# Attention tail: reordered last score, transpose and value steps, with a deeper pool for transposed probabilities and a smaller DMA scratch

A Trainium2 kernel in Tile, reviewed for correctness before it was run.

## The reference

~~~python
import math
import jax, jax.numpy as jnp
from jax import lax
import numpy as np
D_MODEL = 1024
BATCH = 1
SEQ = 256
DEPTH = 2
N_MIXERS = 2
N_HEADS = 16
HEAD_DIM = D_MODEL // N_HEADS
FOX_Q_BLOCK = 128
MOBA_BLOCK = 256
MOBA_TOP_K = 3
MOBA_Q_CHUNK = 32
REL_BUCKETS = 32
REL_MAX_DIST = 128
D_FF = ((8 * D_MODEL // 3 + 255) // 256) * 256
PLE_DIM = 256
RMS_EPS = 1e-6
N_FOX = (DEPTH + 1) // 2
N_MOBA = DEPTH // 2
kernel_name = "hybrid_fox_moba_t5bias_swiglu_ple"
def _rmsnorm(x, g):
    x32 = x.astype(jnp.float32)
    y = x32 * lax.rsqrt(jnp.mean(x32 * x32, axis=-1, keepdims=True) + RMS_EPS)
    return (y * g.astype(jnp.float32)).astype(x.dtype)
def _heads(t):
    b, s, _ = t.shape
    return t.reshape(b, s, N_HEADS, HEAD_DIM).transpose(0, 2, 1, 3)
def _merge_heads(o):
    b, h, s, d = o.shape
    return o.transpose(0, 2, 1, 3).reshape(b, s, h * d)
def _t5_bucket(rel):
    n = jnp.maximum(rel, 0)
    max_exact = REL_BUCKETS // 2
    nf = jnp.maximum(n, 1).astype(jnp.float32)
    large = max_exact + (jnp.log(nf / max_exact) / math.log(REL_MAX_DIST / max_exact)
                         * (REL_BUCKETS - max_exact)).astype(jnp.int32)
    large = jnp.minimum(large, REL_BUCKETS - 1)
    return jnp.where(n < max_exact, n, large)
def _fox_attention(q, k, v, log_f):
    b, h, s, d = q.shape
    nb = s // FOX_Q_BLOCK
    scale = HEAD_DIM ** -0.5
    c = jnp.cumsum(log_f, axis=-1)
    qb = q.reshape(b, h, nb, FOX_Q_BLOCK, d).transpose(2, 0, 1, 3, 4)
    cqb = c.reshape(b, h, nb, FOX_Q_BLOCK).transpose(2, 0, 1, 3)
    key_pos = jnp.arange(s)
    def block(args):
        qblk, cq, j = args
        t = j * FOX_Q_BLOCK + jnp.arange(FOX_Q_BLOCK)
        logits = jnp.einsum('bhqd,bhkd->bhqk', qblk, k).astype(jnp.float32) * scale
        logits = logits + cq[..., None] - c[:, :, None, :]
        logits = jnp.where(key_pos[None, :] <= t[:, None], logits, -jnp.inf)
        probs = jax.nn.softmax(logits, axis=-1).astype(v.dtype)
        return jnp.einsum('bhqk,bhkd->bhqd', probs, v)
    out = lax.map(block, (qb, cqb, jnp.arange(nb)))
    return out.transpose(1, 2, 0, 3, 4).reshape(b, h, s, d)
def _moba_attention(q, k, v, rel_table):
    b, h, s, d = q.shape
    scale = HEAD_DIM ** -0.5
    nblk = -(-s // MOBA_BLOCK)
    pad = nblk * MOBA_BLOCK - s
    kp = jnp.pad(k, ((0, 0), (0, 0), (0, pad), (0, 0)))
    vp = jnp.pad(v, ((0, 0), (0, 0), (0, pad), (0, 0)))
    kb = kp.reshape(b, h, nblk, MOBA_BLOCK, d)
    vb = vp.reshape(b, h, nblk, MOBA_BLOCK, d)
    kmean = jnp.mean(kb.astype(jnp.float32), axis=3).astype(q.dtype)
    n_sel = min(MOBA_TOP_K, nblk)
    n_chunks = s // MOBA_Q_CHUNK
    qc = q.reshape(b, h, n_chunks, MOBA_Q_CHUNK, d).transpose(2, 0, 1, 3, 4)
    table_ht = rel_table.T.astype(jnp.float32)
    bi = jnp.arange(b)[:, None, None, None]
    hi = jnp.arange(h)[None, :, None, None]
    hi5 = jnp.arange(h)[None, :, None, None, None]
    blk_ids = jnp.arange(nblk)
    in_blk = jnp.arange(MOBA_BLOCK)
    def chunk(args):
        qblk, ci = args
        t = ci * MOBA_Q_CHUNK + jnp.arange(MOBA_Q_CHUNK)
        own = (ci * MOBA_Q_CHUNK) // MOBA_BLOCK
        gate = jnp.einsum('bhqd,bhnd->bhqn', qblk, kmean).astype(jnp.float32)
        gate = jnp.where(blk_ids < own, gate, -jnp.inf)
        _, idx = lax.top_k(gate, n_sel)
        sel_valid = idx < own
        kg = kb[bi, hi, idx]
        vg = vb[bi, hi, idx]
        s_g = jnp.einsum('bhqd,bhqnkd->bhqnk', qblk, kg).astype(jnp.float32) * scale
        pos_g = idx[..., None] * MOBA_BLOCK + in_blk
        rel_g = t[None, None, :, None, None] - pos_g
        s_g = s_g + table_ht[hi5, _t5_bucket(rel_g)]
        s_g = jnp.where(sel_valid[..., None], s_g, -jnp.inf)
        ko = lax.dynamic_slice_in_dim(kp, own * MOBA_BLOCK, MOBA_BLOCK, axis=2)
        vo = lax.dynamic_slice_in_dim(vp, own * MOBA_BLOCK, MOBA_BLOCK, axis=2)
        s_o = jnp.einsum('bhqd,bhkd->bhqk', qblk, ko).astype(jnp.float32) * scale
        rel_o = t[:, None] - (own * MOBA_BLOCK + in_blk)[None, :]
        s_o = s_o + table_ht[:, _t5_bucket(rel_o)][None]
        s_o = jnp.where(rel_o >= 0, s_o, -jnp.inf)
        logits = jnp.concatenate(
            [s_g.reshape(b, h, MOBA_Q_CHUNK, n_sel * MOBA_BLOCK), s_o], axis=-1)
        probs = jax.nn.softmax(logits, axis=-1).astype(v.dtype)
        p_g = probs[..., :n_sel * MOBA_BLOCK].reshape(b, h, MOBA_Q_CHUNK, n_sel, MOBA_BLOCK)
        p_o = probs[..., n_sel * MOBA_BLOCK:]
        return (jnp.einsum('bhqnk,bhqnkd->bhqd', p_g, vg)
                + jnp.einsum('bhqk,bhkd->bhqd', p_o, vo))
    out = lax.map(chunk, (qc, jnp.arange(n_chunks)))
    return out.transpose(1, 2, 0, 3, 4).reshape(b, h, s, d)
def setup_inputs(seed: int = 0) -> dict:
    key = jax.random.key(seed)
    ks = jax.random.split(key, 20)
    f32 = jnp.float32
    D, H = D_MODEL, N_HEADS
    res_scale = (2.0 * DEPTH) ** -0.5
    def nrm(k, shape, scale):
        return jax.random.normal(k, shape, f32) * scale
    return {
        "x": nrm(ks[0], (BATCH, SEQ, D), 1.0),
        "p": nrm(ks[1], (DEPTH, BATCH, SEQ, PLE_DIM), 1.0),
        "attn_norm_g": 1.0 + nrm(ks[2], (DEPTH, D), 0.02),
        "fox_w_in": nrm(ks[3], (N_FOX, D, 3 * D + H), D ** -0.5),
        "fox_b_f": 2.0 + nrm(ks[4], (N_FOX, H), 0.5),
        "fox_w_o": nrm(ks[5], (N_FOX, D, D), D ** -0.5 * res_scale),
        "moba_w_in": nrm(ks[6], (N_MOBA, D, 3 * D), D ** -0.5),
        "moba_w_o": nrm(ks[7], (N_MOBA, D, D), D ** -0.5 * res_scale),
        "rel_bias_table": nrm(ks[8], (REL_BUCKETS, H), 0.5),
        "ffn_norm_g": 1.0 + nrm(ks[9], (DEPTH, D), 0.02),
        "ffn_w_in": nrm(ks[10], (DEPTH, D, 2 * D_FF), D ** -0.5),
        "ffn_w_out": nrm(ks[11], (DEPTH, D_FF, D), D_FF ** -0.5 * res_scale),
        "ple_norm_g": 1.0 + nrm(ks[12], (DEPTH, D), 0.02),
        "ple_w_gate": nrm(ks[13], (DEPTH, D, D), D ** -0.5),
        "ple_w_up": nrm(ks[14], (DEPTH, PLE_DIM, D), PLE_DIM ** -0.5 * res_scale),
        "final_norm_g": 1.0 + nrm(ks[15], (D,), 0.02),
    }
def reference(x, p, attn_norm_g, fox_w_in, fox_b_f, fox_w_o, moba_w_in, moba_w_o, rel_bias_table,
              ffn_norm_g, ffn_w_in, ffn_w_out, ple_norm_g, ple_w_gate, ple_w_up, final_norm_g):
    D = D_MODEL
    h = x
    for i in range(DEPTH):
        u = _rmsnorm(h, attn_norm_g[i])
        j = i // N_MIXERS
        if i % N_MIXERS == 0:
            proj = u @ fox_w_in[j]
            q, k, v = _heads(proj[..., :D]), _heads(proj[..., D:2 * D]), _heads(proj[..., 2 * D:3 * D])
            f_logit = proj[..., 3 * D:].astype(jnp.float32) + fox_b_f[j].astype(jnp.float32)
            log_f = jax.nn.log_sigmoid(f_logit).transpose(0, 2, 1)
            o = _fox_attention(q, k, v, log_f)
            h = h + _merge_heads(o) @ fox_w_o[j]
        else:
            proj = u @ moba_w_in[j]
            q, k, v = _heads(proj[..., :D]), _heads(proj[..., D:2 * D]), _heads(proj[..., 2 * D:])
            o = _moba_attention(q, k, v, rel_bias_table)
            h = h + _merge_heads(o) @ moba_w_o[j]
        u = _rmsnorm(h, ffn_norm_g[i])
        gu = u @ ffn_w_in[i]
        h = h + (jax.nn.silu(gu[..., :D_FF]) * gu[..., D_FF:]) @ ffn_w_out[i]
        gate = jax.nn.sigmoid(_rmsnorm(h, ple_norm_g[i]) @ ple_w_gate[i])
        h = h + gate * (p[i] @ ple_w_up[i])
    return _rmsnorm(h, final_norm_g)
_drawn_inputs = setup_inputs
def setup_inputs(seed=0):
    import zlib
    import numpy as np
    out = dict(_drawn_inputs(seed))
    spreads = {}
    factors = {'attn_norm_g': 7.763, 'ffn_norm_g': 5.152, 'ple_norm_g': 8.0, 'final_norm_g': 2.865}
    for name, (base, spread) in spreads.items():
        noise = np.random.default_rng([zlib.crc32(name.encode()), seed]).standard_normal(out[name].shape)
        drawn = base * np.exp(spread * noise) if base else spread * noise
        out[name] = __import__('jax').numpy.asarray(drawn.astype(out[name].dtype))
    for name, factor in factors.items():
        out[name] = (out[name] * factor).astype(out[name].dtype)
    return out
~~~

## The kernel before

This version passed the check below.

Parts that the change does not touch are left out, as marked.

~~~python
import math
from contextlib import ExitStack, contextmanager, nullcontext
import numpy as np
import concourse.bass as bass
import concourse.tile as tile
from concourse import mybir
from concourse._compat import with_exitstack
F32 = mybir.dt.float32
F32R = mybir.dt.float32r
AF = mybir.ActivationFunctionType
ALU = mybir.AluOpType
P = 128
S = 256
D = 1024
KT = D // P
H = 16
DH = 64
NP = H // 2
DFF = 2816
FT = DFF // P
DP = 256
EPS = 1e-6
BUCKETS = 32
MAX_DIST = 128
BIG = 1e30
HW = 1024
HC = 512
NCHUNK = 54
WARM = 8
RAW = 6
RVW = 384
LINE = 64
APART = 16
FURTHER = 8
ENTRY = (0, 1)
PARTS = ((None, 0), (None, 1), (None, 2), (None, 3), (0, 4), (1, 4), (0, 6), (1, 6))
KICK = ((2, 3), (2, 3))
LOOSE = ((4,), (1, 4))
GAP = LINE - FURTHER
WW = HW + GAP
AHEAD = 48
GX = 64 + S
CON = 9 * LINE
@with_exitstack
def trunk(ctx: ExitStack, tc: tile.TileContext, xg, wx, xr, pt, w, cst, gf, rel, hot, rvm, out):
    nc = tc.nc
    one = ctx.enter_context(tc.tile_pool(name="one", bufs=1))
    work = ctx.enter_context(tc.tile_pool(name="work", bufs=2))
    tiny = ctx.enter_context(tc.tile_pool(name="tiny", bufs=2))
    ps = ctx.enter_context(tc.tile_pool(name="ps", bufs=8, space=bass.MemoryType.PSUM))
    dram = ctx.enter_context(tc.tile_pool(name="dram", bufs=1, space=bass.MemoryType.DRAM))
    def bank(name):
        return ps.tile([P, 512], F32, tag="bank", name=name)
# ... lines 54 to 56 left out
    def mm3(o, a, b, start, stop):
        (ah, al), (bh, bl) = a, b
        mm(o, ah, bh, start=start, stop=False, skip_group_check=True)
        mm(o, ah, bl, start=False, stop=False, skip_group_check=True)
        return mm(o, al, bh, start=False, stop=stop, skip_group_check=True)
    first_line = one.tile([P, 32], F32, name="first_line")
    ones = first_line[:, 0:1]
# ... lines 64 to 71 left out
    h = one.tile([P, KT, S], F32, name="h")
    gx = one.tile([P, GX], F32, name="gx")
    nc.scalar.dma_start(gx[:, 0:GX - P], xg[:, 0:GX - P])
    gn = gx[:, 0:7 * KT].rearrange("p (n k) -> p n k", k=KT)
    hw = work.tile([P, 3, S + HW], F32, tag="bias", bufs=1, name="hw")
# ... lines 77 to 79 left out
    def half(at=0, entry=0):
        i = state["next"]
        state["next"] += 1
        if i not in (1, 2):
            raw = work.tile([P, HW + LINE], F32, tag="raw", bufs=RAW, name=f"raw{i}")
        ht, lt = (work.tile([P, HW + 2 * LINE], F32R, tag=n, bufs=6, name=f"{n}{i}") for n in ("whi", "wlo"))
# ... lines 86 to 97 left out
        for c in cs:
# ... lines 99 to 101 left out
            else:
                queue = nc.scalar if i == 0 and c.start else nc.sync
                state["row"] = queue.dma_start(raw[:, c], w[max(i - 2, 0)][:, c])
                if i + c.start == 0:
                    nc.sync.dma_start(gx[:, GX - P:], xg[:, GX - P:])
        if i == 0:
            with tc.issue_after(state["row"].ins):
                table(AF.Exp)
        for c in cs:
            if i < 3 and c.start == 0:
                nc.vector.tensor_copy(hi[:, c], raw[:, c])
                with tc.issue_after(state["hi0"].ins) if i else nullcontext():
                    got, low = nm.block(i, hx[i], 1 if i else 2)
            elif i == 0:
                with tc.issue_after(got.ins):
                    state["hi0"] = nc.scalar.activation(hi[:, c], raw[:, c], AF.Copy)
            else:
                state["hi"] = state[f"hi{i}"] = nc.scalar.activation(hi[:, c], raw[:, c], AF.Copy)
            with tc.issue_after(low.ins) if i == 0 else nullcontext():
                nc.vector.tensor_tensor(lo[:, c], raw[:, c], f32(hi[:, c]), op=ALU.subtract)
        return hi, lo
# ... lines 123 to 125 left out
    def gapped(first=0):
        i = state["next"]
        state["next"] += 1
        raw = work.tile([P, HW + LINE], F32, tag="raw", bufs=RAW, name=f"raw{i}")
        at = slice(APART + FURTHER, APART + FURTHER + WW)
        ht, lt = (work.tile([P, HW + 2 * LINE], F32R, tag=n, bufs=6, name=f"{n}{i}")[:, at] for n in ("whi", "wlo"))
# ... lines 132 to 136 left out
    class Norm:
        def __init__(self, n):
            self.n = n
            self.both = work.tile([P, KT, 2, S], F32R, tag="act", name=f"g{n}")
            self.hi, self.lo = self.both[:, :, 0], self.both[:, :, 1]
            self.sum = work.tile([P, 2, S], F32, tag="row", name=f"sum{n}")
            self.parts = [self.sum]
        def block(self, m, src, parts=1):
# ... lines 145 to 148 left out
            for c in cs:
                low = nc.vector.scalar_tensor_tensor(self.lo[:, m, c], src[:, c], g, f32(self.hi[:, m, c]),
                                                     op0=ALU.mult, op1=ALU.subtract)
            return got, low
        def square(self, b, *src):
            if b:
                self.parts.append(work.tile([P, 2, S], F32, tag="t2k", bufs=3, name=f"sq{self.n}_{b}"))
# ... lines 156 to 169 left out
        def root(self):
# ... lines 171 to 177 left out
            ms = tiny.tile([P, 2], F32, tag="ms", name=f"ms{n}")
            nc.vector.tensor_scalar(ms, self.pr[:, S:S + 2], 1.0 / D, EPS, op0=ALU.mult, op1=ALU.add)
            self.col = tiny.tile([P, 2], F32, tag="col", name=f"col{n}")
            return nc.gpsimd.tensor_tensor(self.col, ms, nhalf, op=ALU.pow)
        def spread(self, scale=1.0):
# ... lines 183 to 186 left out
            self.row = work.tile([P, 2, S], F32, tag="row", name=f"row{n}")
# ... lines 188 to 196 left out
    con = one.tile([P, CON], F32, name="con")
# ... lines 198 to 202 left out
    sel = tiny.tile([P, H], F32R, bufs=1, name="sel")
    nc.gpsimd.tensor_copy(sel, sel32)
    rl = tiny.tile([2 * BUCKETS, H], F32, bufs=1, name="rl")
    rr = tiny.tile([2 * BUCKETS, P], F32R, bufs=1, name="rr")
    ht = work.tile([2 * BUCKETS, RVW], F32, tag="e", bufs=4, name="ht")
    hot2 = work.tile([2 * BUCKETS, RVW], F32R, tag="e", bufs=4, name="hot2")
    rm = work.tile([H, RVW], F32, tag="e", bufs=4, name="rm")
    nhalf = tiny.tile([P, 2], F32, bufs=1, name="nhalf")
    nc.gpsimd.memset(nhalf, -0.5)
    zero = one.tile([P, S], F32, name="zero")
    nc.gpsimd.memset(zero, 0.0)
    v = one.tile([P, 2, D], F32, name="v")
# ... lines 215 to 220 left out
    def pair_unit(bks, c, wt, x, ts=(0, 1), mid=None):
        for kk in range(2):
# ... lines 223 to 225 left out
            for t in ts:
                tokens(bks[t], x(k), t, [w[:, kk * HC:(kk + 1) * HC] for w in wt], k == 0, k == KT - 1)
    def cross(bks, wt, ks, x, start, stop, turn=False):
        hi, lo = wt
        n = len(hi) // len(ks)
# ... lines 231 to 249 left out
    def fox_bias(nm):
        wg = work.tile([P, KT, 2 * H], F32, tag="sg", name="wg")
        nc.gpsimd.memset(wg[:, :, H:], 0.0)
        nc.vector.tensor_tensor(wg[:, :, 0:H], wf32, gn[:, 0, :].unsqueeze(2).to_broadcast([P, KT, H]), op=ALU.mult)
        add4 = work.tile([P, 2 * S], F32, tag="fp", bufs=4, name="add4")[:, 0:P]
# ... lines 255 to 259 left out
        quarters = work.tile([P, S], F32, tag="sg", name="quarters")
# ... lines 261 to 265 left out
        def rest():
            f = work.tile([P, S], F32, tag="sg", name="f")
            nc.vector.tensor_tensor(f, pf[0][:, :S], nm.row[:, 1], op=ALU.mult)
            nc.vector.tensor_scalar(f, f, bfs, None, op0=ALU.add)
            a = work.tile([P, S], F32, tag="sg", name="fabs")
            nc.scalar.activation(a, f, AF.Abs)
            nc.scalar.activation(a, a, AF.Exp, scale=-1.0)
            state["hi"] = nc.scalar.activation(a, a, AF.Ln, bias=1.0)
            nc.vector.scalar_tensor_tensor(f, f, 0.0, a, op0=ALU.min, op1=ALU.subtract)
            cum = one.tile([P, S], F32, name="cum")
            state["sum"] = nc.vector.tensor_tensor_scan(cum, f, zero, 0.0, ALU.add, ALU.add)
            c = one.tile([P, 3 * P], F32R, name="c")
# ... lines 278 to 282 left out
            def add(i, sp):
                d = slice(i % 2 * DH, i % 2 * DH + DH)
                return mm(sp[:, 0:3 * P], sel[d, i:i + 1].to_broadcast([DH, P]), c[d], start=True, stop=False,
                          skip_group_check=True)
            return (lambda i: (mask[:, P:], mask)), add
        rest.gather = gather
        return rest
    def table_parts():
        r8 = rl.unsqueeze(1).to_broadcast([2 * BUCKETS, P // H, H])
        rr8 = rr.rearrange("p (r h) -> p r h", h=H)
        nc.gpsimd.tensor_copy(rr8, r8)
        low = slice(BUCKETS, 2 * BUCKETS)
        nc.gpsimd.tensor_tensor(rr8[low], r8[low], f32(rr8[low]), op=ALU.subtract)
        nc.gpsimd.tensor_copy(hot2, ht)
    def moba_bias():
        pb = bank("pb")
        mm(pb[:, :RVW], rr, hot2, start=True, stop=True)
        rv = work.tile([H, RVW], F32, tag="e", bufs=4, name="rv")
        nc.vector.scalar_tensor_tensor(rv, pb[:H, :RVW], -1.0, rm, op0=ALU.mult, op1=ALU.add)
        d1 = dram.tile([H, RVW], F32, name="d1")
        nc.sync.dma_start(d1, rv)
        d2 = [dram.tile([P, 4, RVW], F32, name=f"d2_{g}") for g in range(4)]
# ... lines 305 to 308 left out
        def load(g):
            if g == 0:
                bias.append(work.tile([P, H, 2 * P], F32, tag="bias", bufs=1, name="bias1"))
# ... lines 312 to 325 left out
    def attention(layer, nm, mid, early, nf):
        vb = [bank(f"v{layer}_{b}") for b in range(4)]
        rest, ahead = None, []
        for c in range(4):
            wt = [early.pop(0) if early else half() for _ in range(2)]
            for kk in range(2):
# ... lines 332 to 339 left out
                if k == KT - 2:
                    with tc.issue_after(got.ins), tc.issue_after(state["hi"].ins):
                        nm.spread(-0.125)
                        if layer == 0:
                            rest.gather()
                    if layer == 0:
                        bias, add = rest()
                        with tc.issue_after(state["hi"].ins), tc.issue_after(state["sum"].ins):
                            ahead.append(blocks())
            if layer == 0 and c == 1:
                with tc.issue_after(state["hi3"].ins):
                    nm.square(0, hx[0], hx[1])
                    nm.square(1, hx[2], hx[3])
                with tc.issue_after(state["hi5"].ins):
                    nm.square(2, hr[:, 1:3])
                    nm.square(3, hr[:, 3:5])
                nm.total()
                rest = mid(nm)
            if layer == 0 and c == 2:
                ahead += [blocks(ENTRY), blocks()]
                with tc.issue_after(nm.root().ins):
                    small()
                ahead.append(blocks())
            if layer == 1:
                moba[1](c)
            if layer == 1 and c == 2:
                nm.root()
        if layer == 1:
            bias, add = mid(nm)()
        for t in range(2):
            for hf in range(2):
                col = nm.col[:, t:t + 1]
                with tc.issue_after(state["hi"].ins):
                    nc.scalar.activation(v[:, t, hf * HC:(hf + 1) * HC], vb[2 * t + hf], AF.Copy, scale=col)
        o = work.tile([P, NP, 2, S], F32R, tag="act", name=f"o{layer}")
        oh, ol = o[:, :, 0], o[:, :, 1]
        qk = {}
        pq = {}
        marks = {}
        @contextmanager
        def held(j):
            with ExitStack() as stack:
                for got in marks.get(j, ()):
                    stack.enter_context(tc.issue_after(got.ins))
                yield
        def project(j, a):
            with held(j - 2):
                if ahead:
                    hi, lo = ahead.pop(0)
                elif j > 2 and (j % 2 == 0 or layer and j == 5) and a == 0 or layer and j == 4:
                    hi, lo = gapped()
                else:
                    hi, lo = blocks(ENTRY if (layer or j) and j in (0, 2) and a == 0 else ())
            if a == 0:
                pq[j] = bank(f"pq{layer}_{j}")
            bk = pq[j]
            for k in range(KT):
                mm3(bk[:, a * S:(a + 1) * S], (hi[k], lo[k]), nm.k(k),
                    start=(k == 0), stop=(k == KT - 1))
            if a == 0:
                return
            del pq[j]
            far = fresh[:]
            fresh.clear()
            for x in far[:1]:
                scaled(*x)
            t = work.tile([P, 2, S], F32, tag="qkt", bufs=3, name=f"qkt{layer}_{j}")
            got = nc.vector.tensor_tensor(t.rearrange("p a s -> p (a s)"), bk,
                                          nm.row.rearrange("p a s -> p (a s)"), op=ALU.mult)
            marks["t"] = marks.get(j - 1, (got,))[0], got
            th = work.tile([P, 3 * P], F32R, tag="qkh", bufs=3, name=f"qkh{layer}_{j}")
            tl = work.tile([P, 3 * P], F32R, tag="qkl", bufs=3, name=f"qkl{layer}_{j}")
            src = t.rearrange("p a s -> p (a s)")[:, P:]
            first = nc.scalar.activation(th, src, AF.Copy)
            with tc.issue_after(got.ins):
                got = nc.vector.tensor_tensor(tl, src, f32(th), op=ALU.subtract)
            marks[j] = first, got
            qk[j] = t, th, tl
            for x in far[1:]:
                with tc.issue_after(first.ins):
                    scaled(*x)
            for x in far:
                with tc.issue_after(got.ins):
                    turn(*x[:2])
        def scores(*js, then=()):
            rows = [slice(s * DH, (s + 1) * DH) for s in range(2)]
            heads = [(2 * j + s, d, qk[j], bank(f"sp{layer}_{2 * j + s}")) for j in js for s, d in enumerate(rows)]
            if add:
                for i, _, _, sp in heads:
                    add(i, sp)
            for _, d, (t, _, _), sp in heads:
                mm(sp[:, 0:P], t[d, 0, 0:P], t[d, 1, 0:P], start=add is None, stop=True, skip_group_check=True)
            for n, (q, k) in enumerate(((1, 1), (1, 2), (2, 1))):
                for _, d, t, sp in heads:
                    got = mm(sp[:, P:3 * P], t[q][d, 0:P], t[k][d, P:], start=False, stop=n == 2,
                             skip_group_check=True)
            if then:
                with tc.issue_after(got.ins):
                    got = values(*then)
            sl = (slice(0, P), slice(P, 3 * P))
            for n, j in enumerate(js):
                del qk[j]
                e = work.tile([P, 2, 3 * P], F32, tag="e", bufs=4, name=f"e{layer}_{j}")
                mn = tiny.tile([P, 2, 2, 2], F32, tag="mn", bufs=4, name=f"mn{layer}_{j}")
                for s in range(2):
                    i, _, _, sp = heads[2 * n + s]
                    for q, b in enumerate(bias(i)):
                        marks["low"] = nc.vector.tensor_tensor_reduce(e[:, s, sl[q]], sp[:, sl[q]], b, 1.0, 3.0e38,
                                                                      ALU.add, ALU.min, mn[:, 0, s, q:q + 1])
                for s in range(2):
                    for q in range(2):
                        nc.scalar.activation(e[:, s, sl[q]], e[:, s, sl[q]], AF.Exp, scale=-1.0,
                                                    bias=mn[:, 0, s, q:q + 1], accum_out=mn[:, 1, s, q:q + 1])
                if j < NP - 3:
                    fresh.append((j, e, mn))
                else:
                    scaled(j, e, mn)
                    fresh.append((j, e))
            return got
        fresh = []
        def inverse(j, mn):
            rc = tiny.tile([P, 2, 2], F32, tag="rc", bufs=4, name=f"rc{layer}_{j}")
            nc.vector.reciprocal(rc, mn[:, 1])
            return rc
        def scaled(j, e, mn):
            rc = inverse(j, mn)
            for s in range(2):
                for q, c in enumerate((slice(0, P), slice(P, 3 * P))):
                    marks["e"] = nc.scalar.activation(e[:, s, c], e[:, s, c], AF.Copy, scale=rc[:, s, q:q + 1])
        def turn(j, e):
            t = work.tile([P, 4, 3, 2, 32], F32, tag="e", bufs=4, name=f"turn{layer}_{j}")
            for s in range(2):
                got = nc.vector.transpose(t[:, :, :, s].rearrange("p c b x -> p b c x"),
                                          e[:, s].rearrange("p (b y c) -> p b c y", b=3, c=4))
            p = work.tile([P, 4, 3, 2, 32], F32, tag="pt", bufs=3, name=f"pt{layer}_{j}")
            for a in range(4):
                queue = nc.sync if j > 4 and a % 2 else nc.gpsimd
                queue.dma_start(p[:, a].rearrange("p b s x -> p (b s x)"),
                                t[32 * a:32 * a + 32].rearrange("p c b s x -> p (c b s x)"))
            for s in range(2):
                pts[2 * j + s] = p[:, :, :, s].rearrange("p a b x -> p b a x")
            return got
        pts = {}
        def values(*js):
            pos = [bank(f"po{layer}_{j}") for j in js]
            heads = [(slice(s * DH, (s + 1) * DH), slice((2 * j + s) * DH, (2 * j + s + 1) * DH), pts.pop(2 * j + s), po)
                     for j, po in zip(js, pos) for s in range(2)]
            for d, c, t, po in heads:
                mm(po[d, :S], v[:, 0, c], t[:, 0:2], start=True, stop=False, skip_group_check=True)
            for d, c, t, po in heads:
                got = mm(po[d, P:S], v[:, 1, c], t[:, 2], start=False, stop=True, skip_group_check=True)
            for j, po in zip(js, pos):
                marks["o"] = split(oh[:, j], ol[:, j], po[:, :S])
            return got
        for j in range(0, NP, 2):
            for i in (j, j + 1):
                project(i, 0)
                project(i, 1)
            if layer + j == 0:
                moba.extend(moba_bias())
            if j == 4:
                values(0)
            got = scores(*range(max(j - 1, 0), min(j + 1, NP - 1)), then=(1, 2, 3) if j == 6 else ())
        wb = [[bank(f"wo{layer}_{hf}_{b}") for b in range(2)] for hf in range(2)]
        ready = {}
        def fetch(n, after):
            with held(after):
                ready[n] = gapped() if n in KICK[layer] else blocks(ENTRY if n in LOOSE[layer] else ())
        def wo(n, after):
            hf, k = PARTS[n]
            if n not in ready:
                fetch(n, after)
            bks, ks = (wb[0] + wb[1], (k,)) if hf is None else (wb[hf], (k, k + 1))
            return cross(bks, ready.pop(n), ks, lambda k: (oh[:, k], ol[:, k]), 0, KT - 1, k == 6)
        def behind(ins, after, *parts):
            with tc.issue_after(ins.ins):
                for a in parts:
                    got = wo(a, after)
            return got
        got = behind(got, 6, 0)
        marks["mid"] = marks[7][0], marks["low"]
        fetch(1, "t")
        fetch(2, "mid")
        with tc.issue_after(state["lo"].ins):
            turn(*fresh.pop(0))
            marks[-6] = marks["e"], turn(*fresh.pop(0))
        with tc.issue_after(got.ins):
            end = scores(NP - 1, then=(4,))
            marks["third"] = marks["o"]
        turn(*fresh.pop(0))
        got = behind(end, "t", 1)
        got = behind(got, "mid", 2)
        got = behind(got, -6, 3)
        with tc.issue_after(got.ins):
            got = values(5, 6, 7)
        got = behind(got, "third", 4)
        behind(got, "third", 5, 6)
        state["o"] = marks["o"]
        for hf in range(2):
            if hf:
                wo(7, "third")
            for b in range(2):
                residual(2 * hf + b, wb[hf][b], None if layer else hx)
                nf.take(2 * hf + b)
    def ffn(layer, nm, filler, np_):
        acc = []
        prod = {}
        def up(fs):
            bks = {f: bank(f"gu{layer}_{f}") for f in fs}
            def step(f, a, wt, k, start):
                mm3(bks[f][:, a * S:(a + 1) * S], (wt[0][k], wt[1][k]), nm.k(k), start, k == KT - 1)
            if fs[0] == 0:
                with ExitStack() as stack:
                    for got in state["o"]:
                        stack.enter_context(tc.issue_after(got.ins))
                    wts = {f: tuple(gapped(6 + a) if f == 0 else blocks() for a in range(2)) for f in fs}
                for k in range(KT):
                    if k == 6:
                        nm.root()
                        table(AF.Silu, nm.col[:, 0:1])
                    for f in fs:
                        for a in range(2):
                            step(f, a, wts[f][a], k, k == 0 and a == 0)
                return fs, bks
            for a in range(2):
                if fs[0] == 2 and a:
                    wt = blocks(ENTRY)
                else:
                    wt = gapped() if a == 0 and fs[0] % 2 == 0 and fs[0] > 2 else blocks()
                for k in range(KT):
                    step(fs[0], a, wt, k, k == 0)
                if fs[0] == 2 and a == 0:
                    nm.spread()
                    gated(*early)
            gated(fs, bks)
        def gated(fs, bks):
            for f in fs:
                t = work.tile([P, 2, S], F32, tag="t2k", bufs=3, name=f"gut{layer}_{f}")
                nc.vector.tensor_tensor(t.rearrange("p a s -> p (a s)"), bks[f],
                                        nm.row.rearrange("p a s -> p (a s)"), op=ALU.mult)
                sg = work.tile([P, S], F32, tag="sg", name=f"sg{layer}_{f}")
                nc.scalar.activation(sg, t[:, 0], AF.Silu)
                nc.vector.tensor_tensor(sg, sg, t[:, 1], op=ALU.mult)
                both = work.tile([P, 2, S], F32R, tag="fp", bufs=4, name=f"fp{layer}_{f}")
                split(both[:, 0], both[:, 1], sg)
                prod[f] = both[:, 0], both[:, 1]
        def down(f, wt):
            cross(acc[0] + acc[1], wt, (f,), lambda k: prod[k], 0, FT - 1)
        def last(f, hf):
            cross(acc[hf], blocks(), (f, f + 1), lambda k: prod[k], 0, FT - 1, f == FT - 2)
        early = up([0, 1])
        acc.extend([bank(f"fo{layer}_{hf}_{b}") for b in range(2)] for hf in range(2))
        for f in range(2, FT, 2):
            up([f])
            up([f + 1])
            if layer == 0 and 4 <= f < 12:
                with tc.issue_after(state["row"].ins):
                    moba[0](f // 2 - 2)
            if f == FT - 6:
                pp = filler()
            if f < FT - 2:
                down(f - 2, blocks())
                down(f - 1, blocks())
        last(FT - 4, 0)
        filler(pp)
        last(FT - 2, 0)
        for hf in range(2):
            if hf:
                last(FT - 4, 1)
                last(FT - 2, 1)
            for b in range(2):
                residual(2 * hf + b, acc[hf][b])
                np_.take(2 * hf + b)
    def ple_in(layer):
        p32 = work.tile([P, 2, S], F32, tag="t2k", bufs=3, name=f"p32_{layer}")
        nc.sync.dma_start(p32, pt[:, layer])
        phi = work.tile([P, 2, S], F32R, tag="e", bufs=4, name=f"phi{layer}")
        plo = work.tile([P, 2, S], F32R, tag="e", bufs=4, name=f"plo{layer}")
        split(phi, plo, p32)
        return phi, plo
    def ple_up(layer, pp):
        phi, plo = pp
        bks = [bank(f"pu{layer}_{b}") for b in range(4)]
        p = lambda k: (phi[:, k], plo[:, k])
        if layer == 0:
            ut = work.tile([P, KT, S], F32, tag="bias", bufs=1, name="ut0")
            wt = [blocks(), blocks()]
            for b in range(4):
                for k in range(2):
                    cross([bks[b]], [w[2 * b:2 * b + 2] for w in wt[k]], (k,) , p, 0, 1)
                nc.scalar.activation(ut[:, 2 * b:2 * b + 2], bks[b].rearrange("p (m s) -> p m s", s=S), AF.Copy)
            return ut
        wt = [half(), half()]
        ut = work.tile([P, 4, D], F32, tag="bias", bufs=1, name="ut1")
        for hf in range(2):
            cols = slice(hf * HC, (hf + 1) * HC)
            for t in range(2):
                bk = bks[2 * hf + t]
                for k in range(2):
                    tokens(bk, p(k), t, [w[:, cols] for w in wt[k]], k == 0, k == 1)
                nc.scalar.activation(ut[:, t, cols], bk, AF.Copy)
        return ut
    def ple(layer, nm, ut, nx):
        bks = [[bank(f"pg{layer}_{hf}_{t}") for t in range(2)] for hf in range(2)]
        def gates(hf):
            for b in range(2):
                sg = work.tile([P, 2, S], F32, tag="t2k", bufs=3, name=f"pgt0_{hf}_{b}")
                at = slice(4 * hf + 2 * b, 4 * hf + 2 * b + 2)
                nc.vector.tensor_tensor(sg, bks[hf][b].rearrange("p (m s) -> p m s", s=S), nm.row, op=ALU.mult)
                nc.scalar.activation(sg, sg, AF.Sigmoid)
                nc.vector.tensor_tensor(sg, sg, ut[:, at], op=ALU.mult)
# ... lines 651 to 665 left out
        end = work.tile([P, 3, D], F32, tag="act", name="end")
        gb, ys = end[:, 2], end[:, 0:2]
        nc.sync.dma_start(gb, bass.AP(tensor=gf.tensor, offset=gf.offset, ap=[[0, P], [1, D]]))
        def by_token(hf):
            o = end[:, hf].rearrange("p (c t m x) -> p c t m x", c=4, t=2, m=4)
            for t in range(2):
                nc.vector.transpose(o[:, :, t].rearrange("p c m x -> p m c x"),
                                    h[:, 4 * hf:4 * hf + 4, t * P:(t + 1) * P].rearrange("p m (c x) -> p m c x", x=32))
            d = dram.tile([P, D], F32, name=f"dh{hf}")
            nc.sync.dma_start(d, end[:, hf])
            for i in range(4):
                nc.sync.dma_start(ht[32 * i:32 * i + 32, hf].rearrange("p a t x -> p a (t x)"),
# ... lines 678 to 682 left out
        def gate(bk, t, c0, c1):
            at = slice(c0, c1)
            sg = work.tile([P, HC], F32, tag="t2k", bufs=3, name=f"pgt{layer}_{t}_{c0}")[:, 0:c1 - c0]
# ... lines 686 to 693 left out
        for c in range(4):
            pair_unit(bks[0], c, half(), nm.k)
            if c == 1:
                with tc.issue_after(nm.root().ins):
                    nc.gpsimd.drain()
                table(AF.Sigmoid, nm.col[:, 0:1])
                with tc.issue_after(nm.added.ins):
                    for hf in range(2):
                        by_token(hf)
        for t in range(2):
            gate(bks[0][t], t, 0, HC)
        ss = tiny.tile([P, 2, 3], F32, tag="ssf", bufs=1, name="ssf")
        ms = tiny.tile([P, 2, 3], F32, tag="msf", bufs=1, name="msf")
        col = tiny.tile([P, 2], F32, tag="col", name="colf")
        def square(t, i, c0, c1):
            sq = work.tile([P, HC], F32, tag="t2k", bufs=3, name=f"sqf{t}_{i}")
# ... lines 710 to 716 left out
        def part(t, i, bk):
# ... lines 718 to 729 left out
            sq = work.tile([P, HC], F32, tag="t2k", bufs=3, name=f"sql{i}")
# ... lines 731 to 744 left out
            for k in range(KT):
                c0 = (k % 2) * HC + i * S
                tokens(lb[i][:, i * S:(i + 1) * S], nm.k(k), 1, [w[:, c0:c0 + S] for w in wts[k // 2]],
                       k == 0, k == KT - 1)
            last = part(1, i, lb[i])
        for c0 in (0, HC):
            c = slice(c0, c0 + HC)
            with tc.issue_after(last.ins):
                nc.scalar.activation(ys[:, 0, c], ys[:, 0, c], AF.Copy, scale=col[:, 0:1])
            rows(0, c0, c0 + HC, nc.sync)
        nc.scalar.activation(ys[:, 1, 0:HC], ys[:, 1, 0:HC], AF.Copy, scale=col[:, 1:2])
        rows(1, 0, HC, nc.scalar)
        for c in (slice(HC, HC + S), slice(HC + S, D)):
            nc.vector.scalar_tensor_tensor(ys[:, 1, c], ys[:, 1, c], col[:, 1:2], gb[:, c], op0=ALU.mult, op1=ALU.mult)
            rows(1, c.start, c.stop, nc.sync)
    for layer in range(2):
        nf = Norm(3 * layer + 1)
        if layer == 0:
            attention(0, nm, fox_bias, first, nf)
        else:
            attention(1, nm, lambda _: (lambda: moba[2]), [], nf)
        got = []
        np_ = Norm(3 * layer + 2)
        ffn(layer, nf, lambda pp=None: ple_in(layer) if pp is None else got.append(ple_up(layer, pp)), np_)
        nm = Norm(3) if layer == 0 else None
        ple(layer, np_, got[0], nm)
def _entered(first):
    return [first] + [k for k in range(KT) if k != first]
def _gapped(a, first=0):
    t = a.reshape(P, KT, P)[:, _entered(first)].reshape(P, HW)
    return np.concatenate([t[:, :P], np.zeros((P, GAP), t.dtype), t[:, P:]], axis=1)
def _turned(a):
    t = a.reshape(a.shape[:-1] + (2, 4, 4, 32))
    return np.swapaxes(t, -3, -2).reshape(a.shape)
def _rows(a):
    return list(a.reshape(-1, P, D))
def _cols(a, b):
    n = a.shape[1] // P
    t = np.stack([a, b]).reshape(2, KT, P, n, P)
    return list(t.transpose(3, 0, 2, 1, 4).reshape(2 * n, P, HW))
def _wide(a, c, hf):
    t = a.reshape(-1, P, D)[list(c), :, hf * HC:(hf + 1) * HC]
    return t.transpose(1, 0, 2).reshape(P, HW)
def _buckets():
    m = np.arange(RVW)
    n = np.maximum(S - 1 - m, 0)
    half = BUCKETS // 2
    nf = np.maximum(n, 1).astype(np.float32)
    large = half + (np.log(nf / np.float32(half)) / np.float32(math.log(MAX_DIST / half))
                    * np.float32(BUCKETS - half)).astype(np.int32)
    b = np.where(n < half, n, np.minimum(large, BUCKETS - 1))
    hot = np.zeros((BUCKETS, RVW), np.float32)
    hot[b[:S], m[:S]] = 1.0
    mask = np.zeros((H, RVW), np.float32)
    mask[:, S:] = BIG
    return hot, mask
def kernel(x, p, attn_norm_g, fox_w_in, fox_b_f, fox_w_o, moba_w_in, moba_w_o, rel_bias_table,
           ffn_norm_g, ffn_w_in, ffn_w_out, ple_norm_g, ple_w_gate, ple_w_up, final_norm_g):
    import concourse.bacc as bacc
    from concourse.bass_utils import run_bass_kernel_spmd
    ar = lambda a: np.asarray(a)
    x, p = ar(x), ar(p)
    fw, mw = ar(fox_w_in)[0], ar(moba_w_in)[0]
    fin, fout = ar(ffn_w_in), ar(ffn_w_out)
    seq = []
    for i in range(2):
        wi = fw if i == 0 else mw
        wo = ar(fox_w_o)[0] if i == 0 else ar(moba_w_o)[0]
        seq += _rows(wi[:, 2 * D:3 * D])
        seq += [_gapped(a) if n % 4 == 0 and n > 4 or i and n in (9, 10) else a
                for n, a in enumerate(_cols(wi[:, :D], wi[:, D:2 * D]))]
        a = [_rows(wo)[k] if hf is None else _wide(wo, (k, k + 1), hf) for hf, k in PARTS]
        seq += [_gapped(t) if n in KICK[i] else t for n, t in enumerate(a)]
        a = _cols(fin[i][:, :DFF], fin[i][:, DFF:])
        a[0:2] = [_gapped(a[n], 6 + n) for n in range(2)]
        for f in range(4, FT, 2):
            a[2 * f] = _gapped(a[2 * f])
        o = _rows(fout[i])
        seq += a[0:4]
        for f in range(2, FT, 2):
            seq += a[2 * f:2 * f + 4]
            if f < FT - 2:
                seq += o[f - 2:f]
        seq.append(_wide(fout[i], (FT - 4, FT - 3), 0))
        seq += _rows(_turned(ar(ple_w_up)[i]) if i else ar(ple_w_up)[i])
        seq += [_wide(fout[i], (f, f + 1), hf) for f, hf in ((FT - 2, 0), (FT - 4, 1), (FT - 2, 1))]
        a = [_wide(_turned(ar(ple_w_gate)[i]) if i else ar(ple_w_gate)[i], (2 * c, 2 * c + 1), hf) for hf in range(2) for c in range(4)]
        seq += a if i else [_gapped(t) for t in a]
    xt = x[0].T.reshape(KT, P, S)
    wx = np.stack([np.concatenate([xt[k], seq[k]], axis=1) for k in (1, 2)])
    w = np.stack([np.pad(a, ((0, 0), (0, WW - a.shape[1]))) for a in seq[:1] + seq[3:]])
    assert w.shape == (4 * NCHUNK - 2, P, WW)
    g = [ar(attn_norm_g)[0], ar(ffn_norm_g)[0], ar(ple_norm_g)[0],
         ar(attn_norm_g)[1], ar(ffn_norm_g)[1], ar(ple_norm_g)[1], ar(final_norm_g)]
    gains = np.stack(g).reshape(7, KT, P).transpose(2, 0, 1)
    tri = np.where(np.arange(P)[None, :] > np.arange(P)[:, None], np.float32(BIG), np.float32(0))
    hot, rvm = _buckets()
    cst = np.concatenate([np.zeros((P, P), np.float32), tri, np.eye(P, dtype=np.float32),
                          fw[:, 3 * D:].reshape(KT, P, H).transpose(1, 0, 2).reshape(P, P),
                          np.tile(np.eye(32, dtype=np.float32)[:, :H], (4, 1)), np.tile(ar(fox_b_f)[0][:, None], (8, 1))],
                         axis=1)
    cst = np.pad(cst, ((0, 0), (0, CON - cst.shape[1])))
    ins = {
        "xg": np.concatenate([np.pad(gains.reshape(P, 7 * KT), ((0, 0), (0, GX - S - 7 * KT))), xt[0]], axis=1),
        "wx": wx,
        "xr": xt[3:].transpose(1, 0, 2).reshape(P, S + HW),
        "pt": p[:, 0].transpose(0, 2, 1).reshape(2, DP // P, P, S).transpose(2, 0, 1, 3),
        "w": w,
        "cst": cst,
        "gf": ar(final_norm_g)[None, :],
        "rel": np.tile(ar(rel_bias_table), (2, 1)),
        "hot": np.tile(hot, (2, 1)),
        "rvm": rvm,
    }
    ins = {k: np.ascontiguousarray(v) for k, v in ins.items()}
    nc = bacc.Bacc("TRN2", target_bir_lowering=False, num_devices=1)
    args = [nc.dram_tensor(k, v.shape, mybir.dt.from_np(v.dtype), kind="ExternalInput").ap()
            for k, v in ins.items()]
    out = nc.dram_tensor("out", (S, D), F32, kind="ExternalOutput").ap()
    with tile.TileContext(nc) as tc:
        trunk(tc, *args, out)
    r = run_bass_kernel_spmd(nc, [ins], core_ids=[0])
    return r.results[0]["out"].reshape(1, S, D)
~~~

## The change

The change reshapes the end of each attention layer so that the last head pair's scores are issued earlier and TensorE is not held up by value products whose transposed probabilities arrive late. Pairs 1 and 2 get their value products behind the scores of pairs 5 and 6, and pairs 3 and 4 move down to join pairs 5, 6 and 7. The `pt` pool grows from three to five buffers so that more transposed probability tiles can wait. The dynamic DMA scratch is halved to pay for that space.

~~~diff
--- before.py
+++ after.py
@@ -470,9 +470,9 @@
             t = work.tile([P, 4, 3, 2, 32], F32, tag="e", bufs=4, name=f"turn{layer}_{j}")
             for s in range(2):
                 got = nc.vector.transpose(t[:, :, :, s].rearrange("p c b x -> p b c x"),
                                           e[:, s].rearrange("p (b y c) -> p b c y", b=3, c=4))
-            p = work.tile([P, 4, 3, 2, 32], F32, tag="pt", bufs=3, name=f"pt{layer}_{j}")
+            p = work.tile([P, 4, 3, 2, 32], F32, tag="pt", bufs=5, name=f"pt{layer}_{j}")
             for a in range(4):
                 queue = nc.sync if j > 4 and a % 2 else nc.gpsimd
                 queue.dma_start(p[:, a].rearrange("p b s x -> p (b s x)"),
                                 t[32 * a:32 * a + 32].rearrange("p c b s x -> p (c b s x)"))
@@ -498,9 +498,9 @@
             if layer + j == 0:
                 moba.extend(moba_bias())
             if j == 4:
                 values(0)
-            got = scores(*range(max(j - 1, 0), min(j + 1, NP - 1)), then=(1, 2, 3) if j == 6 else ())
+            got = scores(*range(max(j - 1, 0), min(j + 1, NP - 1)), then=(1, 2) if j == 6 else ())
         wb = [[bank(f"wo{layer}_{hf}_{b}") for b in range(2)] for hf in range(2)]
         ready = {}
         def fetch(n, after):
             with held(after):
@@ -521,18 +521,20 @@
         fetch(1, "t")
         fetch(2, "mid")
         with tc.issue_after(state["lo"].ins):
             turn(*fresh.pop(0))
+        with tc.issue_after(got.ins):
+            end = scores(NP - 1)
+        with tc.issue_after(marks["low"].ins):
             marks[-6] = marks["e"], turn(*fresh.pop(0))
-        with tc.issue_after(got.ins):
-            end = scores(NP - 1, then=(4,))
-            marks["third"] = marks["o"]
         turn(*fresh.pop(0))
         got = behind(end, "t", 1)
         got = behind(got, "mid", 2)
         got = behind(got, -6, 3)
         with tc.issue_after(got.ins):
+            values(3, 4)
             got = values(5, 6, 7)
+        marks["third"] = marks["o"]
         got = behind(got, "third", 4)
         behind(got, "third", 5, 6)
         state["o"] = marks["o"]
         for hf in range(2):
@@ -856,9 +858,9 @@
         "hot": np.tile(hot, (2, 1)),
         "rvm": rvm,
     }
     ins = {k: np.ascontiguousarray(v) for k, v in ins.items()}
-    nc = bacc.Bacc("TRN2", target_bir_lowering=False, num_devices=1)
+    nc = bacc.Bacc("TRN2", target_bir_lowering=False, num_devices=1, dynamic_dma_scratch_size=8192)
     args = [nc.dram_tensor(k, v.shape, mybir.dt.from_np(v.dtype), kind="ExternalInput").ap()
             for k, v in ins.items()]
     out = nc.dram_tensor("out", (S, D), F32, kind="ExternalOutput").ap()
     with tile.TileContext(nc) as tc:
~~~

## The check

The check is the build for the chip, then a run in the instruction-level simulator with its race detector on. The run must end, and the outputs must be finite and agree with the reference within bounds. The ways it can end:

A. it passes
B. a data race: two accesses to the same memory (SBUF, PSUM or DRAM) that nothing orders, a PSUM bank conflict among them
C. a semaphore race: a wait that different increments can meet, or an increment or clear that is not ordered with a wait and can change what the wait sees
D. deadlock or hang: instructions wait on each other for ever, whether the build finds the cycle, the simulator stops, or the run times out
E. NaN or inf turns up in an output or on the way
F. wrong values: finite, but they differ from the reference by more than the check allows
G. a read of memory that was never written or still holds another tile's data, or an access out of bounds
H. the build refuses the kernel: no space, an operand or instruction that the hardware rules do not allow, or a check of the builder such as low-precision accumulation
I. the chip stops the program with an error

## The review, before the run

**SBUF space.** A `pt` tile is 4·3·2·32·4 = 3072 bytes per partition, so two more cost 6144. The Trainium skill's SBUF page puts the descriptor scratch at 16 KiB per partition; 8192 gives back 8 KiB. It fits if the builder honours the argument. The `turn` DMAs write 128 runs of 768 bytes, few per engine, so the smaller ring should hold them.

**`pt` slots (5).** Turns 0 to 4 take the five slots. `pt5` reuses `pt0`, read by `values(0)`. `pt6` and `pt7` reuse `pt1` and `pt2`, read by `values(1, 2)` behind the scores of 5 and 6. Nothing here waits on later code.

**`e` slots (4).** The new first-write order is e5, e6, turn5, e7, turn6, turn7. turn5 takes turn3's slot and e7 takes turn4's, once their DMAs finish. `pt4` no longer waits for a release. turn6 takes e5's slot after turn5 has read it, and turn7 takes e6's after turn6. No cycle.

**PSUM banks (8).** `wb` holds four from part 0 onward. The other four rotate through sp14, sp15, po3, po4, then po5 to po7. po5 and po6 need the sp banks, released by the `tensor_tensor_reduce` reads; po7 needs po3, released by its `split`. No cycle.

**Issue edges.** turn6 now follows `marks["low"]`, the last reduce of `scores(7)`. `marks["e"]` is now pair 7's scaling, so chunk 3's conversions start later. Those scores depend on PE work through `wo` part 0, not on turn6. Later, but acyclic. `marks["third"]` is set before parts 4 to 7 use it.

**Output projection against `o`: the place of least trust.** `values(*js)` is the only writer of `oh[:, j]` and `ol[:, j]`, through `split(oh[:, j], ol[:, j], po[:, :S])`. The readers are the `wo` parts, through `lambda k: (oh[:, k], ol[:, k])`. In code order:

- `values(0)` runs at j == 4, and `values(1, 2)` with the scores of 5 and 6. Slices 0, 1 and 2 are written.
- Part 0 reads k = 0, part 1 reads k = 1, part 2 reads k = 2. These are safe.
- `got = behind(got, -6, 3)` runs part 3. `PARTS[3]` is `(None, 3)`, so `cross` reads `oh[:, 3]` and `ol[:, 3]`.
- Only afterwards comes `values(3, 4)`, inside `issue_after(got.ins)` with `got` being part 3's last matmul.

The old `then=(1, 2, 3)` wrote slice 3 before part 3. The new order writes it after its only reader. Tile derives dependencies from code order, so it makes the `split` of pair 3 wait for part 3's read. The explicit issue edge also fixes the PE order as projection first. Neither the scheduler nor a semaphore can repair this: it is an ordered read before write, not a race.

In layer 0, `o0` is in tag `act` with two buffers. `g0` still holds one while projections read it, and `g1` is first written only at the residuals. In the visible code no earlier tile uses `o0`'s slot, so slice 3 was never written and the simulator has NaN there. Part 3 feeds those bytes into all four `wb` accumulators. In layer 1 the slot would hold an older tile's data.

**Other parts.** Parts 4 and 5 read k = 4, 5 and parts 6 and 7 read k = 6, 7, all after `values(5, 6, 7)`. Weight order, layouts and accumulation flags are unchanged.

The cause is a read of unwritten bytes. The remaining doubt is whether it is reported as that or as a NaN in the matmul result.

Chances: A 3%, B 2%, C 1%, D 4%, E 27%, F 4%, G 55%, H 3%, I 1%.

Forecast: G

## The result

The version read memory that it had not written, or went out of bounds.

~~~text
RuntimeError: Attempt to read data for sbuf tensor o0_369 (id: 71) accessed memory that's uninitialized
~~~

## The repair

A later version passed the same check. Against the failing version:

~~~diff
--- before.py
+++ after.py
@@ -517,28 +517,28 @@
                     got = wo(a, after)
             return got
         got = behind(got, 6, 0)
         marks["mid"] = marks[7][0], marks["low"]
         fetch(1, "t")
         fetch(2, "mid")
         with tc.issue_after(state["lo"].ins):
             turn(*fresh.pop(0))
         with tc.issue_after(got.ins):
-            end = scores(NP - 1)
+            end = scores(NP - 1, then=(3,))
         with tc.issue_after(marks["low"].ins):
             marks[-6] = marks["e"], turn(*fresh.pop(0))
         turn(*fresh.pop(0))
         got = behind(end, "t", 1)
         got = behind(got, "mid", 2)
         got = behind(got, -6, 3)
         with tc.issue_after(got.ins):
-            values(3, 4)
-            got = values(5, 6, 7)
+            values(4, 5)
+            got = values(6, 7)
         marks["third"] = marks["o"]
         got = behind(got, "third", 4)
         behind(got, "third", 5, 6)
         state["o"] = marks["o"]
         for hf in range(2):
             if hf:
                 wo(7, "third")
             for b in range(2):
                 residual(2 * hf + b, wb[hf][b], None if layer else hx)
~~~

## Which parts matter

Each of these was run through the same check:

- only the part of the repair at lines 534 to 535 (from `values(3, 4)`) of the failing version: read memory that it had not written, or went out of bounds, as before

## Why

**The fault.** In the failing version a chunk of the output projection reads pair 3's attention output before any instruction writes it. `PARTS[3]` is `(None, 3)`, so part 3 runs `cross` with `ks = (3,)` and the lambda `(oh[:, k], ol[:, k])`. In the printed code, the slices of `o` are written only by the `split(oh[:, j], ol[:, j], po[:, :S])` inside `values`.

The calls of `values` and `wo` in layer 0, in code order:

- `values(0)` at j == 4, then `then=(1, 2) if j == 6` inside the scores of pairs 5 and 6. Slices 0, 1 and 2 now have writers.
- Part 0, then `end = scores(NP - 1)`, which no longer carries a `then`.
- Parts 1 and 2, which read slices 1 and 2.
- `got = behind(got, -6, 3)`, which reads slice 3.
- `values(3, 4)`, the first and only writer of slice 3 in the printed code, inside `issue_after` of the instruction that part 3's `cross` returns.

The version before had `then=(1, 2, 3)`, so slice 3 was written well ahead of part 3. The change dropped 3 from that tuple and placed pair 3's value product one statement too late. No wait is missing. The code asks for the read first, and both the code-order dependency and the explicit issue edge keep it first. The tool therefore reports an uninitialized read of `o0_369`, a tile whose name comes from `name=f"o{layer}"` with layer 0, and not a race.

**The repair.** `end = scores(NP - 1, then=(3,))` puts `values(3)` behind pair 7's score matmuls. That is before parts 1, 2 and 3 in code order, so slice 3 has its writer before its reader. This cures the cause; it does not merely silence the check. The pair's transposed probabilities exist by then, because `turn` for pairs 3 and 4 runs in the projection of pair 6.

The other lines, `values(4, 5)` and `values(6, 7)`, do not cure anything alone. That part was run by itself and failed as before, which fits: with 3 removed there and not added to the scores, nothing writes slice 3 at all.

They are still needed to some extent. `values` takes its input with `pts.pop(2 * j + s)`, so leaving `values(3, 4)` beside `then=(3,)` would pop pair 3 twice and raise a KeyError while the kernel is traced (not run). Taking 3 out of that call would be enough. Splitting the rest as 4, 5 and 6, 7 instead of 4 and 5, 6, 7 looks like a matter of grouping (not run).

The five `pt` buffers, the halved `dynamic_dma_scratch_size`, the moved `turn` under `marks["low"]` and the later `marks["third"]` all remain in the version that passed. They are not the fault.

**Not settled.** The message names the tile but not the slice or the instruction; that it is slice 3 read by part 3 comes from the code order and the repair. Which of `oh` and `ol` is refused first is not shown, since the body of `cross` is left out. Layer 1 has the same order but was not reached.

## On a chip

It would do harm: part 3 would multiply whatever bytes lay in slice 3 of `o` and add the product into all four `wb` accumulators, in both layers, and so into `h`, while pair 3's true contribution would be lost. This rests on the order in the code; what a chip does on reading SBUF that was never written is not shown.

## The review in hindsight

The review was right in letter and in cause. The deciding step was to list each call of `values` against each entry of `PARTS` in code order. That led to "Only afterwards comes `values(3, 4)`", with part 3's last matmul as the instruction it must follow. It also separated this from a race: the order is enforced, but it is the wrong order.

Its prediction that no earlier tile had used the slot of `o0` in layer 0 agrees with the tool's word "uninitialized". The 27% left on E reflected doubt about whether the read itself or a NaN in its product would be reported first; the run shows that the read is refused.

It left open whether the smaller DMA scratch and the two extra `pt` buffers fit. The repaired version keeps both and passes. No flaw in the reasoning shows against the result.

## What to carry to other kernels

When a producer call is moved or regrouped, write down for each slice of the shared tile its first writer and first reader in code order, and compare them one index at a time. Tile builds its waits from the order in which the code is written, so a read placed before its write is kept that way and no semaphore mends it. Be most careful with tables such as `PARTS` that hide the index a consumer reads, and with an explicit issue edge that puts the writer behind the reader.
